# A change to a kernel

A Trainium2 kernel in Tile for eight cores. Each change is traced through the code before it is run; then its result is given, and at the end why.

## The inputs

From the reference program:

~~~python
D_MODEL = 1024
BATCH = 1
SEQ = 512
DEPTH = 2
N_META = 16
CHUNK = 128
PAD = (-N_META) % CHUNK
RET_HEADS = 4
RET_DK = 48
RET_DV = 96
RET_QK = RET_HEADS * RET_DK
RET_W = RET_HEADS * RET_DV
POOL_WINDOWS = (2, 4, 8, 16)
POOL_GROUP = 64
POOL_W = len(POOL_WINDOWS) * POOL_GROUP
FOX_HEADS = 6
FOX_DH = 64
FOX_W = FOX_HEADS * FOX_DH
D_MIX = RET_W + POOL_W + FOX_W
IN_SPLITS = (RET_QK, RET_QK, RET_W, RET_W, POOL_W, FOX_W, FOX_W, FOX_W, FOX_HEADS)
D_IN = sum(IN_SPLITS)
D_FF = -(-8 * D_MODEL // (3 * 256)) * 256
ROPE_BASE = 10000.0
LN_EPS = 1e-5
NEG_INF = -1e30
ALPHA = (2.0 * DEPTH) ** 0.25
BETA = (8.0 * DEPTH) ** -0.25
kernel_name = 'hymba_style_retention_pool_fox_deepnorm'
_drawn_inputs = setup_float32
def setup_float32(seed: int = 0) -> dict:
    key = jax.random.key(0)
    ks = jax.random.split(key, 20)
    f32 = jnp.float32
    x = jax.random.normal(ks[0], (BATCH, SEQ, D_MODEL), f32)
    meta = jax.random.normal(ks[1], (N_META, D_MODEL), f32)
    ln_emb_g = 1.0 + 0.01 * jax.random.normal(ks[2], (D_MODEL,), f32)
    ln_emb_b = 0.01 * jax.random.normal(ks[3], (D_MODEL,), f32)
    w_in = jax.random.normal(ks[4], (DEPTH, D_MODEL, D_IN), f32) * D_MODEL ** -0.5
    b_f = jax.random.uniform(ks[5], (DEPTH, FOX_HEADS), f32, 1.0, 4.0)
    ret_gn_g = 1.0 + 0.01 * jax.random.normal(ks[6], (DEPTH, RET_W), f32)
    pool_w = jax.random.normal(ks[7], (DEPTH, len(POOL_WINDOWS), POOL_GROUP, POOL_GROUP), f32) * POOL_GROUP ** -0.5
    pool_scale = 1.0 + 0.1 * jax.random.normal(ks[8], (DEPTH, POOL_W), f32)
    w_out = jax.random.normal(ks[9], (DEPTH, D_MIX, D_MODEL), f32) * (D_MIX ** -0.5) * BETA
    ln1_g = 1.0 + 0.01 * jax.random.normal(ks[10], (DEPTH, D_MODEL), f32)
    ln1_b = 0.01 * jax.random.normal(ks[11], (DEPTH, D_MODEL), f32)
    w_ffn1 = jax.random.normal(ks[12], (DEPTH, D_MODEL, D_FF), f32) * D_MODEL ** -0.5
    w_ffn3 = jax.random.normal(ks[13], (DEPTH, D_MODEL, D_FF), f32) * D_MODEL ** -0.5
    w_ffn2 = jax.random.normal(ks[14], (DEPTH, D_FF, D_MODEL), f32) * (D_FF ** -0.5) * BETA
    ln2_g = 1.0 + 0.01 * jax.random.normal(ks[15], (DEPTH, D_MODEL), f32)
    ln2_b = 0.01 * jax.random.normal(ks[16], (DEPTH, D_MODEL), f32)
    return {'x': x, 'meta': meta, 'ln_emb_g': ln_emb_g, 'ln_emb_b': ln_emb_b,
            'w_in': w_in, 'b_f': b_f, 'ret_gn_g': ret_gn_g, 'pool_w': pool_w,
            'pool_scale': pool_scale, 'w_out': w_out, 'ln1_g': ln1_g, 'ln1_b': ln1_b,
            'w_ffn1': w_ffn1, 'w_ffn3': w_ffn3, 'w_ffn2': w_ffn2,
            'ln2_g': ln2_g, 'ln2_b': ln2_b}
def setup_float32(seed=0):
    import zlib
    import numpy as np
    out = dict(_drawn_inputs(seed))
    spreads = {}
    factors = {'ln_emb_g': 5.024,
     'ln_emb_b': 5.38,
     'ret_gn_g': 8.0,
     'ln1_g': 3.896,
     'ln1_b': 3.778,
     'ln2_g': 3.724,
     'ln2_b': 3.998}
    for name, (base, spread) in spreads.items():
        noise = np.random.default_rng([zlib.crc32(name.encode()), seed]).standard_normal(out[name].shape)
        drawn = base * np.exp(spread * noise) if base else spread * noise
        out[name] = __import__('jax').numpy.asarray(drawn.astype(out[name].dtype))
    for name, factor in factors.items():
        out[name] = (out[name] * factor).astype(out[name].dtype)
    return out
def setup_inputs():
    return {k: jnp.asarray(v).astype(jnp.bfloat16) for k, v in setup_float32(0).items()}
~~~

## The kernel

This version passes the check below.

~~~python
import numpy as np
import ml_dtypes
from concourse import mybir
import concourse.bass as bass
BF = mybir.dt.bfloat16
HF = mybir.dt.float16
F32 = mybir.dt.float32
AF = mybir.ActivationFunctionType
OP = mybir.AluOpType
AX = mybir.AxisListType
D = 1024
NM = 16
L = 528
ALPHA = 4.0 ** 0.25
EPS = 1e-5
NEG = -1e30
OQR, OKR, OVR, OGR, OU, OQF, OKF, OVF, OFL = 0, 192, 384, 768, 1152, 1408, 1792, 2176, 2560
def input_shard_spec():
    S = ("core_a", "core_b", "hbm")
    return {
        "meta": (S, None),
        "w_ffn1": (None, None, S),
        "w_ffn3": (None, None, S),
        "w_ffn2": (None, S, None),
    }
def _pack(sections):
    off, o = {}, 0
    for name, a in sections:
        off[name] = (o, a.shape[-1])
        o += a.shape[-1]
    return off, o
def _consts():
    bf = ml_dtypes.bfloat16
    com = []
    com.append(("I16", np.eye(128, dtype=np.float32)))
    com.append(("aI", np.eye(128, dtype=np.float32) * ALPHA))
    com.append(("ones", np.full((128, 128), 1.0 / D, np.float32)))
    i = np.arange(128)
    cb = [("I", np.eye(128, dtype=np.float32))]
    cb.append(("cm", np.where(i[None, :] <= i[:, None], 0.0, NEG).astype(np.float32)))
    cb.append(("cmT", np.where(i[:, None] <= i[None, :], 0.0, NEG).astype(np.float32)))
    R = np.zeros((128, 128), np.float32)
    for b in (0, 64):
        for a in range(24):
            R[b + a, b + a + 24] = -1.0
            R[b + 24 + a, b + a] = 1.0
    com.append(("RT", np.ascontiguousarray(R.T)))
    inv = 10000.0 ** (-np.arange(24, dtype=np.float32) / 24)
    ang = np.arange(L, dtype=np.float32)[None, :] * inv[:, None]
    cos = np.zeros((128, L), np.float32)
    sin = np.zeros((128, L), np.float32)
    for b in (0, 24, 64, 88):
        cos[b:b + 24] = np.cos(ang)
        sin[b:b + 24] = np.sin(ang)
    com.append(("cos", cos))
    com.append(("sin", sin))
    Gm = np.zeros((128, 64), np.float32)
    Gm[0:48, 0:48] = 1.0 / 96
    Gm[64:112, 0:48] = 1.0 / 96
    com.append(("G", Gm))
    coff, cw = _pack(com)
    C = np.concatenate([a for _, a in com], 1).astype(np.float16)
    boff, bw = _pack(cb)
    CB = np.concatenate([a for _, a in cb], 1).astype(bf)
    per = []
    for r in range(8):
        s = []
        g = 1.0 - 2.0 ** (-5.0 - (r // 2))
        sc = 48.0 ** -0.5
        x = np.arange(512)[None, :].astype(np.float64)
        j = np.arange(128)[:, None].astype(np.float64)
        s.append(("DT", np.where(x >= j, g ** np.maximum(x - j, 0), 0.0) * sc))
        a = np.arange(L)[None, :].astype(np.float64)
        dm = np.where(a >= j, g ** np.maximum(a - j, 0), 0.0) * sc
        dm[16:] = 0
        s.append(("DTm", dm))
        def band(w):
            P = np.zeros((L, L))
            for t in range(L):
                lo = max(t + 1 - w, 0)
                P[t, lo:t + 1] = 1.0 / (t + 1 - lo)
                P[t, t] -= 1.0
            PT = P.T
            d = PT[16 + 128:16 + 256, 16 + 128:16 + 256]
            p = PT[16:16 + 128, 16 + 128:16 + 256]
            mp = np.zeros((128, 128)); mp[:16] = PT[0:16, 16:144]
            mm = np.zeros((128, 16)); mm[:16] = PT[0:16, 0:16]
            return d, p, mp, mm
        z = [np.zeros((128, 128))] * 3 + [np.zeros((128, 16))]
        b64 = z if r < 6 else band((8, 16)[r - 6])
        b16 = band(2 if r < 4 else 4)
        for nm, bb in (("B64", b64), ("B16", b16)):
            for q, arr in zip(("d", "p", "mp", "mm"), bb):
                s.append((nm + q, arr))
        qa = np.zeros((128, 4)); qa[:, 0:2] = 1.0; qa[:, 3] = -60000.0 if r >= 6 else 0.0
        s.append(("qa", qa))
        ca = np.zeros((128, 4)); ca[:, 2:4] = 1.0
        s.append(("ca", ca))
        poff, pw = _pack(s)
        per.append(np.concatenate([a for _, a in s], 1))
    P = np.stack(per).astype(np.float16)
    f = []
    jj, ii = np.meshgrid(i, i, indexing="ij")
    f.append(("U", np.where(jj <= ii, 1.0, 0.0)))
    f.append(("one", np.ones((128, 128))))
    f.append(("eps", np.full((128, 1), EPS)))
    e2 = np.full((128, 1), EPS); e2[112:] = 1.0
    f.append(("eps2", e2))
    ab = np.zeros((128, 1)); ab[112:] = 1.0
    f.append(("addb", ab))
    foff, fw = _pack(f)
    Fc = np.concatenate([a for _, a in f], 1).astype(np.float32)
    fp = np.zeros((8, 128, 2), np.float32); fp[6:, :, 0] = 1.0; fp[:6, :, 1] = 1.0
    return (C, coff, cw), (CB, boff, bw), (P, poff, pw), (Fc, foff, fw), fp
def kernel(tc, ins, outs):
    nc = tc.nc
    V, A, P, T, SP = nc.vector, nc.scalar, nc.gpsimd, nc.tensor, nc.sync
    ET = mybir.EngineType
    RG = [list(range(8))]
    (C, coff, cw), (CB, boff, bw), (PC, poff, pw), (FC, foff, fw), fpc = _consts()
    dC = nc.inline_tensor(C, "kc_common")
    dB = nc.inline_tensor(CB, "kc_bf16")
    dP = nc.inline_tensor(PC, "kc_percore")
    dF = nc.inline_tensor(FC, "kc_f32")
    dFp = nc.inline_tensor(fpc, "kc_ispool")
    with (
        tc.sbuf_pool(name="w", bufs=1) as wp,
        tc.sbuf_pool(name="act", bufs=1) as sp,
        tc.psum_pool(name="ps", bufs=1) as pp,
        nc.allow_non_contiguous_dma(reason="column slices"),
        nc.allow_low_precision(reason="16-bit working tiles"),
        tc.manual_schedule(engines={ET.PE, ET.Activation, ET.DVE, ET.SP}),
    ):
        def psum(tag, shape=(128, 512), dt=F32):
            n = {"pj": 4, "c0": 2, "c1": 2}[tag]
            return pp.tile(list(shape), dt, name="ps_" + tag, tag=tag, bufs=n)
        pid = SP.snap(SP.partition_id())
        xt = sp.tile([96, D], BF, name="xt")
        V.memset(xt[32:64, :], 0.0)
        xv = ins["x"][0].rearrange("(g r s) d -> g r s d", g=2, r=8)
        for gi in range(2):
            SP.dma_start(out=xt[64 * gi:64 * gi + 32, :], in_=xv[gi, bass.ds(pid, 1)].rearrange("o s d -> (o s) d"))
        cC = wp.tile([128, cw], HF, name="cC")
        cB = wp.tile([128, bw], BF, name="cB")
        cF = wp.tile([128, fw], F32, name="cF")
        cP = wp.tile([128, pw], HF, name="cP")
        ispt = wp.tile([128, 2], F32, name="ispt")
        vr = wp.tile([80, 128], BF, name="vrows")
        A.dma_start(out=cB[:], in_=dB[:, :])
        A.dma_start(out=xt[32:34, :], in_=ins["meta"][:, :])
        A.dma_start(out=cC[:, 0:128], in_=dC[:, 0:128])
        for q, nm in enumerate(("ln_emb_g", "ln_emb_b")):
            A.dma_start(out=vr[8 * q:8 * q + 8, :], in_=ins[nm].rearrange("(m p) -> m p", p=128))
        A.preload_act_table_set("natural_log_exp_and_others")
        epst = wp.tile([128, 1], F32, name="epst")
        V.memset(epst[:], EPS)
        half = SP.snap(pid % 2)
        oth = nc.s_assert_within(SP.snap(pid + 1 - 2 * half), 0, 7)
        isp = SP.snap((pid + 2) // 8)
        foxh = nc.s_assert_within(SP.snap(pid * (1 - isp) + 5 * isp), 0, 5)
        qoff = nc.s_assert_within(SP.snap(OQF + 64 * pid - isp * (OKF - OU + 64 * 4)), OU - 384, OKF - 64)
        pgrp = nc.s_assert_within(SP.snap(2 + isp * (pid - 6)), 2, 3)
        def cc(n):
            if n in boff:
                o, w = boff[n]
                return cB[:, o:o + w]
            o, w = coff[n]
            return cC[:, o:o + w]
        def cp(n):
            o, w = poff[n]
            return cP[:, o:o + w]
        def cf(n):
            o, w = foff[n]
            return cF[:, o:o + w]
        W = [{}, {}]
        def alloc_in(l):
            w = W[l]
            w["v"] = wp.tile([128, 8, 161], BF, name=f"wv{l}")
            w["t1"] = wp.tile([128, 8, 128], BF, name=f"wt1{l}")
            w["t2"] = wp.tile([128, 8, 112], BF, name=f"wt2{l}")
            w["gu"] = wp.tile([128, 8, 128], BF, name=f"wg{l}")
            P.memset(w["t2"][:, :, 48:64], 0.0)
            P.memset(w["gu"][:, :, 112:128], 0.0)
        sm = wp.tile([128, 2, 2], BF, name="sm")
        smf = wp.tile([128, 2, 2], F32, name="smf")
        pw = wp.tile([64, 2, 160], BF, name="pw")
        pF = wp.tile([64, 2, 80], HF, name="poolF")
        P.memset(sm[:], 0.0)
        def load_small():
            SP.dma_start(out=pw[:, :, 0:64], in_=ins["pool_w"][:, bass.ds(pgrp, 1)].rearrange("l o c d -> (o c) l d"))
            SP.dma_start(out=pw[:, :, 64:80], in_=ins["pool_w"][:, bass.ds(pid // 4, 1), :, bass.ds(16 * (pid % 4), 16)].rearrange("l o c d -> (o c) l d"))
            SP.dma_start(out=pw[:, :, 80:144], in_=ins["pool_scale"][:, bass.ds(64 * pgrp, 64)].unsqueeze(0).to_broadcast([64, 2, 64]))
            SP.dma_start(out=pw[:, :, 144:160], in_=ins["pool_scale"][:, bass.ds(16 * pid, 16)].unsqueeze(0).to_broadcast([64, 2, 16]))
            SP.dma_start(out=ispt[:], in_=dFp[bass.ds(pid, 1)].rearrange("o p f -> (o p) f"))
            SP.dma_start(out=sm[:, :, 0:1], in_=ins["b_f"][:, bass.ds(foxh, 1)].unsqueeze(0).to_broadcast([128, 2, 1]))
            SP.dma_start(out=sm[64:112, :, 1:2], in_=ins["ret_gn_g"][:, bass.ds(48 * pid, 48)].rearrange("l (p o) -> p l o", o=1))
        def load_in(l):
            w = W[l]
            wi = ins["w_in"][l].rearrange("(k p) c -> p k c", p=128)
            SP.dma_start(out=w["t1"][:, :, 0:64], in_=wi[:, :, bass.ds(qoff, 64)])
            SP.dma_start(out=w["t1"][:, :, 64:128], in_=wi[:, :, bass.ds(qoff + 384, 64)])
            SP.dma_start(out=w["gu"][:, :, 0:64], in_=wi[:, :, bass.ds(OU + 64 * (pid // 4), 64)])
            SP.dma_start(out=w["gu"][:, :, 64:112], in_=wi[:, :, bass.ds(OGR + 48 * pid, 48)])
        def load_in2(l):
            w = W[l]
            wi = ins["w_in"][l].rearrange("(k p) c -> p k c", p=128)
            SP.dma_start(out=w["v"][:, :, 0:64], in_=wi[:, :, bass.ds(OVF + 64 * foxh, 64)])
            SP.dma_start(out=w["v"][:, :, 64:112], in_=wi[:, :, bass.ds(OVR + 48 * oth, 48)])
            SP.dma_start(out=w["v"][:, :, 112:160], in_=wi[:, :, bass.ds(OVR + 48 * pid, 48)])
            SP.dma_start(out=w["v"][:, :, 160:161], in_=wi[:, :, bass.ds(OFL + foxh, 1)])
            if l == 0:
                load_small()
            SP.dma_start(out=w["t2"][:, :, 0:48], in_=wi[:, :, bass.ds(OQR + 48 * (pid // 2), 48)])
            SP.dma_start(out=w["t2"][:, :, 64:112], in_=wi[:, :, bass.ds(OKR + 48 * (pid // 2), 48)])
        def prep_small():
            V.tensor_copy(smf[:], sm[:])
            V.tensor_tensor(pF[:], pw[:, :, 0:80], pw[:, :, 80:160], OP.mult)
            V.tensor_scalar(pF[:, :, 0:64], pF[:, :, 0:64], ispt[0:64, 0:1], None, OP.mult)
        def prep_in(l):
            w = W[l]
            V.tensor_scalar(w["v"][:, :, 0:64], w["v"][:, :, 0:64], ispt[:, 1:2], None, OP.mult)
        def load_out(l, gate):
            w = W[l]
            wo = wp.tile([128, 8, D], BF, name=f"wo{l}")
            s = ins["w_out"][l]
            gate(wo[0:1, 0:1, 0:1])
            SP.dma_start(out=wo[0:64, 0:6, :], in_=s[640:1024, :].rearrange("(r p) d -> p r d", p=64))
            SP.dma_start(out=wo[0:64, 6:8, :], in_=s[512:640, :].rearrange("(r p) d -> p r d", p=64))
            SP.dma_start(out=wo[64:112, :, :], in_=s[0:384, :].rearrange("(r p) d -> p r d", p=48))
            SP.dma_start(out=wo[112:128, :, :], in_=s[384:512, :].rearrange("(r p) d -> p r d", p=16))
            w["o"] = wo
        def load_f13(l, gate):
            w = W[l]
            f1 = wp.tile([128, 8, 352], BF, name=f"f1{l}")
            f3 = wp.tile([128, 8, 352], BF, name=f"f3{l}")
            gate(f1[0:1, 0:1, 0:1])
            SP.dma_start(out=f1[:], in_=ins["w_ffn1"][l].rearrange("(k p) c -> p k c", p=128))
            SP.dma_start(out=f3[:], in_=ins["w_ffn3"][l].rearrange("(k p) c -> p k c", p=128))
            w["f1"], w["f3"] = f1, f3
        def load_f2(l, gate):
            w = W[l]
            f2 = wp.tile([128, 3, D], BF, name=f"f2{l}")
            gate(f2[0:1, 0:1, 0:1])
            SP.dma_start(out=f2[:, 0:2, :], in_=ins["w_ffn2"][l, 0:256, :].rearrange("(k p) c -> p k c", p=128))
            SP.dma_start(out=f2[0:96, 2, :], in_=ins["w_ffn2"][l, 256:352, :])
            w["f2"] = f2
        alloc_in(0)
        load_in(0)
        alloc_in(1)
        ST = []
        for l in range(2):
            s = {}
            s["kx"] = sp.tile([128, L], HF, name=f"kx{l}")
            s["qx"] = sp.tile([128, L], HF, name=f"qx{l}")
            s["kr"] = sp.tile([48, L], HF, name=f"kr{l}")
            s["qr"] = sp.tile([48, L], HF, name=f"qr{l}")
            s["vt"] = sp.tile([128, 5, 272], HF, name=f"vt{l}")
            s["fb"] = sp.tile([128, 5], F32, name=f"fb{l}")
            s["lf"] = sp.tile([128, 5], F32, name=f"lf{l}")
            s["ca"] = sp.tile([128, 5, 4], HF, name=f"ca{l}")
            s["qa"] = sp.tile([128, 5, 4], HF, name=f"qa{l}")
            P.memset(s["vt"][:, :, 64:128], 1.0)
            P.memset(s["vt"][:, :, 128:256].rearrange("p j (a b) -> p j a b", a=2)[:, :, :, 48:64], 0.0)
            P.memset(s["fb"][:], 1e4)
            P.memset(s["qx"][64:68, :], 1.0)
            ST.append(s)
        st = sp.tile([96, 2, 6], F32, name="bst")
        mv = sp.tile([96, 2], F32, name="bmv")
        for h in range(2):
            V.bn_stats(st[:, h, :], xt[:, 512 * h:512 * h + 512])
        V.bn_aggr(mv[:], st[:].rearrange("p a b -> p (a b)"))
        rs = sp.tile([96, 1], F32, name="rs0")
        A.activation(rs[:], mv[:, 1:2], AF.Ln, bias=epst[0:96])
        A.activation(rs[:], rs[:], AF.Exp, scale=-0.5)
        zt = sp.tile([96, D], HF, name="zt")
        V.tensor_scalar(zt[:], xt[:], mv[:, 0:1], rs[:, 0:1], OP.subtract, OP.mult)
        vec = wp.tile([128, 80], BF, name="vec")
        vp = psum("pj", (128, 16), BF)
        T.transpose(vp[:], vr[0:16, :], cc("I")[0:16, 0:16])
        A.copy(vec[:, 0:16], vp[:])
        tp = psum("pj", (128, 8, 96), HF)
        for m in range(8):
            T.transpose(tp[:, m, :], zt[:, 128 * m:128 * m + 128], cc("I16")[0:96, 0:96])
        def gb(i, n):
            return vec[:, 8 * i:8 * i + 8].unsqueeze(2).to_broadcast([128, 8, n])
        def allgather(src, n, g):
            full = sp.tile([128, 8, 8, n], HF, name="hfull", tag=f"hfull{g}", bufs=1)
            with tc.collective(replica_groups=RG, shared_outs=[full[:]], sems=1) as c:
                (rsem,) = c.sems
                inc = c.remote_dma_broadcast_einops(full[:], src[:], remote_sem=rsem, repeat="R p k f -> S p R k f")
                c.wait_inc(rsem, inc, acquire=[full[:]])
            return full
        def a2a(src, shape, tag, pat):
            dst = sp.tile(shape, HF, name="a2a_" + tag, tag="a2a_" + tag, bufs=1)
            with tc.collective(replica_groups=RG, shared_outs=[dst[:]], sems=1) as c:
                (rsem,) = c.sems
                inc = c.remote_dma_broadcast_einops(dst[:], src[:], remote_sem=rsem, rearrange=pat)
                c.wait_inc(rsem, inc, acquire=[dst[:]])
            return dst
        hown, hf = {}, {}
        for g in range(2):
            n = 34 if g == 0 else 32
            o = 0 if g == 0 else 64
            t1 = sp.tile([128, 8, n], HF, name="e1", tag="e1", bufs=2)
            h0 = sp.tile([128, 8, n], HF, name="hown", tag=f"hown{g}", bufs=3)
            V.tensor_tensor(t1[:], tp[:, :, o:o + n], gb(0, n), OP.mult)
            V.tensor_tensor(h0[:], t1[:], gb(1, n), OP.add)
            hown[g] = h0
            hf[g] = allgather(h0, n, g)
            if g == 0:
                V.tensor_copy(W[0]["v"][0:1, 0:1, 0:1], h0[0:1, 0:1, 0:1])
                load_in2(0)
                for q, nm in enumerate(("ln1_g", "ln1_b", "ln2_g", "ln2_b")):
                    A.dma_start(out=vr[16 + 16 * q:32 + 16 * q, :], in_=ins[nm].rearrange("l (m p) -> (l m) p", p=128))
                A.dma_start(out=cF[:], in_=dF[:, :])
        SP.dma_start(out=cC[:, 128:], in_=dC[:, 128:])
        SP.dma_start(out=cP[:], in_=dP[bass.ds(pid, 1)].rearrange("o p f -> (o p) f"))
        def init_masks():
            for l in range(2):
                V.tensor_copy(ST[l]["ca"][:], cp("ca").unsqueeze(1).to_broadcast([128, 5, 4]))
                V.tensor_copy(ST[l]["qa"][:], cp("qa").unsqueeze(1).to_broadcast([128, 5, 4]))
        def gate_on(t):
            def f(ap):
                V.tensor_copy(ap, t)
            return f
        def ln_a(g, X, n):
            xb = sp.tile([128, 8, 2, n], BF, name="xb", tag=f"xb{g}", bufs=1)
            A.activation(xb[:, :, 1, :], X, AF.Square)
            V.tensor_copy(xb[:, :, 0, :], X)
            return xb
        def ln_b(X, xb, n, gi, bi, out):
            stt = psum("pj", (128, 2, n))
            for m in range(8):
                T.matmul(stt[:], lhsT=cc("ones"), rhs=xb[:, m], start=(m == 0), stop=(m == 7))
            ms = sp.tile([128, n], F32, name="lms", tag="lms", bufs=2)
            V.tensor_copy(ms[:], stt[:, 0, :])
            v = sp.tile([128, n], F32, name="lv", tag="lv", bufs=2)
            V.tensor_tensor(v[:], ms[:], ms[:], OP.mult)
            V.tensor_tensor(v[:], stt[:, 1, :], v[:], OP.subtract)
            A.activation(v[:], v[:], AF.Ln, bias=epst[:])
            r = sp.tile([128, n], HF, name="lr", tag="lr", bufs=2)
            A.activation(r[:], v[:], AF.Exp, scale=-0.5)
            z = sp.tile([128, 8, n], HF, name="lz", tag="lz", bufs=2)
            V.tensor_tensor(z[:], X, ms[:].unsqueeze(1).to_broadcast([128, 8, n]), OP.subtract)
            V.tensor_tensor(z[:], z[:], r[:].unsqueeze(1).to_broadcast([128, 8, n]), OP.mult)
            V.tensor_tensor(z[:], z[:], gb(gi, n), OP.mult)
            V.tensor_tensor(out, z[:], gb(bi, n), OP.add)
        def ccols(j):
            return (0, 16) if j == 0 else (16 + 128 * (j - 1), 128)
        CY = 0.00045
        def chain(g):
            nc_ = 272 if g == 0 else 256
            c0 = 0 if g == 0 else 272
            xo = 16 if g == 0 else 0
            cols = slice(c0, c0 + nc_)
            js = [0, 1, 2] if g == 0 else [3, 4]
            pc = f"c{g}"
            for l in range(2):
                s, w = ST[l], W[l]
                H = hf[g]
                qx, kx, qa, ca, vt = s["qx"], s["kx"], s["qa"], s["ca"], s["vt"]
                hn = sp.tile([128, 8, 272], HF, name="hn", tag=f"hn{g}", bufs=1)
                for kk in range(0, 8, 4):
                    (A.copy if kk and g == 0 else V.tensor_copy)(hn[:, kk:kk + 4, xo:xo + 256].rearrange("p k (r s) -> p r k s", s=32), H[:, :, kk:kk + 4, 0:32])
                if g == 0:
                    V.tensor_copy(hn[:, :, 0:16].rearrange("p k (r s) -> p r k s", s=2), H[:, :, :, 32:34])
                if l == 0 and g == 1:
                    load_out(0, gate_on(H[0:1, 0:1, 0, 0:1]))
                    load_f13(0, gate_on(H[0:1, 0:1, 0, 0:1]))
                if l == 1 and g == 0:
                    prep_in(1)
                def proj(wt, m):
                    p = psum("pj", (128, 272))
                    for k in range(8):
                        r_ = hn[:, k, 0:nc_] if g == 0 else H[:, :, k, :]
                        T.matmul(p[0:m, 0:nc_], lhsT=wt[:, k, :], rhs=r_, start=(k == 0), stop=(k == 7))
                    return p
                p1 = proj(w["t1"], 128)
                V.tensor_copy(kx[0:64, cols], p1[64:128, 0:nc_])
                A.activation(qx[0:64, cols], p1[0:64, 0:nc_], AF.Copy, scale=0.125)
                yield 8 * 272 * CY, 0
                pg = proj(w["gu"], 128)
                uT = sp.tile([64, 272], HF, name="uT", tag=f"uT{g}", bufs=1)
                A.copy(uT[:, 0:nc_], pg[0:64, 0:nc_])
                gt = sp.tile([128, 272], F32, name="gt", tag="gt", bufs=2)
                A.activation(gt[64:128, 0:nc_], pg[64:128, 0:nc_], AF.Exp, scale=-1.0)
                V.tensor_scalar(gt[64:128, 0:nc_], gt[64:128, 0:nc_], 1e18, None, OP.min)
                A.activation(gt[64:128, 0:nc_], gt[64:128, 0:nc_], AF.Ln, bias=1.0)
                A.activation(gt[64:128, 0:nc_], gt[64:128, 0:nc_], AF.Exp, scale=-1.0)
                gate = sp.tile([128, 272], HF, name="gate", tag=f"gate{g}", bufs=1)
                if l == 0 and g == 0:
                    prep_small()
                    prep_in(0)
                V.scalar_tensor_tensor(gate[64:128, 0:nc_], pg[64:128, 0:nc_], smf[64:128, l, 1:2], gt[64:128, 0:nc_], OP.mult, OP.mult)
                yield 8 * 272 * CY, 0
                for j in js:
                    pv = psum("pj", (128, 177))
                    cj, wj = ccols(j)
                    for k in range(8):
                        T.matmul(pv[0:wj, 0:161], lhsT=hn[:, k, cj - c0:cj - c0 + wj], rhs=w["v"][:, k, :], start=(k == 0), stop=False, skip_group_check=True)
                    T.matmul(pv[0:wj, 0:64], lhsT=kx[0:64, cj:cj + wj], rhs=pF[:, l, 0:64], start=False, stop=False, skip_group_check=True)
                    T.matmul(pv[0:wj, 161:177], lhsT=uT[:, cj - c0:cj - c0 + wj], rhs=pF[:, l, 64:80], start=True, stop=True, skip_group_check=True)
                    V.tensor_scalar(s["fb"][0:wj, j:j + 1], pv[0:wj, 160:161], smf[0:wj, l, 0:1], None, OP.add)
                    V.tensor_copy(vt[0:wj, j, 0:64], pv[0:wj, 0:64])
                    A.copy(vt[0:wj, j, 128:256].rearrange("p (a b) -> p a b", a=2)[:, :, 0:48],
                           pv[0:wj, 64:160].rearrange("p (a b) -> p a b", a=2))
                    A.copy(vt[0:wj, j, 256:272], pv[0:wj, 161:177])
                j0, j1 = js[0], js[-1] + 1
                nj = j1 - j0
                fb = s["fb"]
                fa = sp.tile([128, 3], F32, name="fa", tag="fa", bufs=2)
                V.scalar_tensor_tensor(fa[:, 0:nj], fb[:, j0:j1], -1.0, fb[:, j0:j1], OP.mult, OP.max)
                A.activation(fa[:, 0:nj], fa[:, 0:nj], AF.Exp, scale=-1.0)
                A.activation(fa[:, 0:nj], fa[:, 0:nj], AF.Ln, bias=1.0)
                V.scalar_tensor_tensor(s["lf"][:, j0:j1], fb[:, j0:j1], 0.0, fa[:, 0:nj], OP.min, OP.subtract)
                yield nj * 8 * 200 * CY, 0
                p2 = proj(w["t2"], 112)
                qk = sp.tile([112, 272], HF, name="qk", tag=f"qk{g}", bufs=1)
                A.copy(qk[:, 0:nc_], p2[0:112, 0:nc_])
                yield 8 * 272 * CY, 0.3
                if l == 0 and g == 0:
                    init_masks()
                    vp2 = psum("pj", (128, 80), BF)
                    T.transpose(vp2[:], vr[:], cc("I")[0:80, 0:80])
                    A.copy(vec[:, 16:80], vp2[:, 16:80])
                cs = psum("pj", (128, 8))
                T.matmul(cs[:, j0:j1], lhsT=cf("U"), rhs=s["lf"][:, j0:j1], start=True, stop=False)
                mats = []
                for sh in range(1, 5):
                    lo, hi = max(j0, sh), j1
                    if lo < hi:
                        mats.append((lo, hi, sh))
                for q, (lo, hi, sh) in enumerate(mats):
                    T.matmul(cs[:, lo:hi], lhsT=cf("one"), rhs=s["lf"][:, lo - sh:hi - sh], start=False, stop=(q == len(mats) - 1))
                V.tensor_scalar(ca[:, j0:j1, 0], cs[:, j0:j1], -1.0, None, OP.mult)
                V.scalar_tensor_tensor(ca[:, j0:j1, 1], cs[:, j0:j1], -1.0, ca[:, j0:j1, 0], OP.mult, OP.subtract)
                pr = psum("pj", (112, 272))
                T.matmul(pr[:, 0:nc_], lhsT=cc("RT")[0:112, 0:112], rhs=qk[:, 0:nc_], start=True, stop=True)
                ra = sp.tile([112, 272], HF, name="ra", tag="ra", bufs=2)
                rb = sp.tile([112, 272], HF, name="rb", tag="rb", bufs=2)
                V.tensor_tensor(ra[:, 0:nc_], qk[:, 0:nc_], cc("cos")[0:112, cols], OP.mult)
                V.tensor_tensor(rb[:, 0:nc_], pr[:, 0:nc_], cc("sin")[0:112, cols], OP.mult)
                V.tensor_tensor(s["qr"][:, cols], ra[0:48, 0:nc_], rb[0:48, 0:nc_], OP.add)
                V.tensor_tensor(s["kr"][:, cols], ra[64:112, 0:nc_], rb[64:112, 0:nc_], OP.add)
                yield 0.3, 0.2
                cr = psum("pj", (128, 272))
                for j in js:
                    cj, wj = ccols(j)
                    T.matmul(cr[64:68, cj - c0:cj - c0 + wj], lhsT=ca[0:wj, j, :], rhs=cc("I")[0:wj, 0:wj], start=True, stop=True)
                A.copy(kx[64:68, cols], cr[64:68, 0:nc_])
                yield 0.15, 0.5
                qmeta = g == 0 and l == 0
                qjs = ([0] if qmeta else []) + ([1, 2] if g == 0 else [3, 4])
                i0 = ccols(qjs[0])[0]
                i1 = 272 if g == 0 else 528
                ni = i1 - i0
                kjs = [0, 1, 2] if g == 0 else [0, 1, 2, 3, 4]
                for j in qjs:
                    cj, wj = ccols(j)
                    end = cj + wj
                    lo = 16 if end > 512 else 0
                    S = psum("pj", (128, 512))
                    T.matmul(S[0:wj, 0:end - lo], lhsT=qx[0:66, cj:end], rhs=kx[0:66, lo:end], start=True, stop=False)
                    T.matmul(S[0:wj, cj - lo:end - lo], lhsT=cc("I")[0:wj, 0:wj], rhs=cc("cm")[0:wj, 0:wj], start=False, stop=True)
                    if lo:
                        S2 = psum("pj", (128, 16))
                        T.matmul(S2[:], lhsT=qx[0:66, cj:end], rhs=kx[0:66, 0:16], start=True, stop=True)
                        mm = sp.tile([128, 2], F32, name="mm", tag="mm", bufs=2)
                        V.tensor_reduce(mm[:, 1:2], S2[:], AX.X, OP.max)
                        V.tensor_reduce(mm[:, 0:1], S[:, 0:end - lo], AX.X, OP.max)
                        V.tensor_reduce(qa[0:wj, j, 2:3], mm[:], AX.X, OP.max, negate=True)
                    else:
                        V.tensor_reduce(qa[0:wj, j, 2:3], S[0:wj, 0:end], AX.X, OP.max, negate=True)
                of = psum(pc, (128, 272))
                orr = psum(pc, (128, 272))
                def ret_scores(j):
                    cj, wj = ccols(j)
                    lo = max(cj, i0)
                    n = i1 - lo
                    Sr = psum("pj", (128, 272))
                    T.matmul(Sr[0:wj, 0:n], lhsT=s["kr"][:, cj:cj + wj], rhs=s["qr"][:, lo:i1], start=True, stop=True)
                    rt = sp.tile([128, 272], HF, name="rt", tag=f"rt{g}", bufs=5)
                    dt = cp("DTm")[0:16, lo:i1] if j == 0 else cp("DT")[:, lo - cj:i1 - cj]
                    V.tensor_tensor(rt[0:wj, 0:n], Sr[0:wj, 0:n], dt, OP.mult)
                    return rt
                def fox_scores(j):
                    cj, wj = ccols(j)
                    lo = max(cj, i0)
                    n = i1 - lo
                    diag = cj >= i0
                    Sp = psum("pj", (128, 272))
                    T.matmul(Sp[0:wj, 0:n], lhsT=kx[0:68, cj:cj + wj], rhs=qx[0:68, lo:i1], start=True, stop=not diag)
                    if diag:
                        T.matmul(Sp[0:wj, 0:wj], lhsT=cc("I")[0:wj, 0:wj], rhs=cc("cmT")[0:wj, 0:wj], start=False, stop=True)
                    pt = sp.tile([128, 272], HF, name="pt", tag=f"pt{g}", bufs=3)
                    A.activation(pt[0:wj, 0:n], Sp[0:wj, 0:n], AF.Exp)
                    return pt
                def pv_mm(acc, c_, t, j, first):
                    cj, wj = ccols(j)
                    lo = max(cj, i0)
                    T.matmul(acc[:, lo - i0:ni], lhsT=vt[0:wj, j, c_:c_ + 128], rhs=t[0:wj, 0:i1 - lo], start=first, stop=False, skip_group_check=True)
                rts = [ret_scores(j) for j in kjs]
                yield 0.2 * len(qjs) + 0.1 * len(kjs), 0.7
                mr = psum("pj", (128, 272))
                for j in qjs:
                    cj, wj = ccols(j)
                    T.matmul(mr[64:68, cj - i0:cj - i0 + wj], lhsT=qa[0:wj, j, :], rhs=cc("I")[0:wj, 0:wj], start=True, stop=True)
                A.copy(qx[64:68, i0:i1], mr[64:68, 0:ni])
                for q, j in enumerate(kjs):
                    pv_mm(orr, 128, rts[q], j, q == 0)
                bands = []
                for j in qjs:
                    if j == 0:
                        bands.append((j, 0, 16, "mm"))
                    elif j == 1:
                        bands += [(j, 0, 16, "mp"), (j, 1, 128, "d")]
                    else:
                        bands += [(j, j - 1, 128, "p"), (j, j, 128, "d")]
                for q, (j, kj, kw, nm) in enumerate(bands):
                    cj, wj = ccols(j)
                    T.matmul(orr[96:128, cj - i0:cj - i0 + wj], lhsT=vt[0:kw, kj, 240:272], rhs=cp("B16" + nm)[0:kw, 0:wj],
                             start=False, stop=q == len(bands) - 1, skip_group_check=True)
                ob = sp.tile([128, 272], HF, name="ob", tag=f"ob{g}", bufs=1)
                os2 = sp.tile([128, 272], BF, name="os2", tag=f"os2{g}", bufs=1)
                V.tensor_copy(ob[:, 0:ni], orr[:, 0:ni])
                A.activation(os2[:, 0:ni], orr[:, 0:ni], AF.Square)
                yield 0.12 * len(kjs) + 0.35, 0
                pts = {}
                for q, j in enumerate(kjs):
                    pts[j] = fox_scores(j)
                    if q:
                        pv_mm(of, 0, pts[kjs[q - 1]], kjs[q - 1], q == 1)
                    yield 0.25, 0.3
                pv_mm(of, 0, pts[kjs[-1]], kjs[-1], False)
                for q, (j, kj, kw, nm) in enumerate(bands):
                    cj, wj = ccols(j)
                    T.matmul(of[0:64, cj - i0:cj - i0 + wj], lhsT=vt[0:kw, kj, 0:64], rhs=cp("B64" + nm)[0:kw, 0:wj],
                             start=False, stop=q == len(bands) - 1, skip_group_check=True)
                n = 34 if qmeta else 32
                src = sp.tile([128, 8, n], HF, name="osrc", tag=f"osrc{g}", bufs=1)
                xq = 16 if qmeta else 0
                me = psum("pj", (128, 272))
                e2 = psum("pj", (128, 272))
                T.matmul(me[64:128, 0:ni], lhsT=cc("G"), rhs=ob[:, 0:ni], start=True, stop=True)
                T.matmul(e2[64:128, 0:ni], lhsT=cc("G"), rhs=os2[:, 0:ni], start=True, stop=True)
                v = sp.tile([128, 272], F32, name="gv", tag="gv", bufs=2)
                ll = sp.tile([64, 272], F32, name="ll", tag="ll", bufs=2)
                hs = slice(64, 128)
                A.activation(v[hs, 0:ni], me[hs, 0:ni], AF.Square)
                V.tensor_tensor(v[hs, 0:ni], e2[hs, 0:ni], v[hs, 0:ni], OP.subtract)
                A.activation(ll[:, 0:ni], of[64:128, 0:ni], AF.Ln, bias=ispt[64:128, 0:1])
                A.activation(v[hs, 0:ni], v[hs, 0:ni], AF.Ln, bias=cf("eps2")[hs])
                rr = sp.tile([128, 272], HF, name="rr", tag="rr", bufs=2)
                A.activation(rr[hs, 0:ni], v[hs, 0:ni], AF.Exp, scale=-0.5)
                A.activation(ll[:, 0:ni], ll[:, 0:ni], AF.Exp, scale=-1.0)
                z = sp.tile([128, 272], HF, name="gz", tag="gz", bufs=2)
                V.tensor_tensor(z[hs, 0:ni], ob[hs, 0:ni], me[hs, 0:ni], OP.subtract)
                V.tensor_tensor(z[hs, 0:ni], z[hs, 0:ni], rr[hs, 0:ni], OP.mult)
                go = i0 - c0
                r32 = lambda ap: ap.rearrange("p (r s) -> p r s", s=32)
                r2 = lambda ap: ap.rearrange("p (r s) -> p r s", s=2)
                V.scalar_tensor_tensor(src[hs, :, 0:32], r32(gate[hs, go + xq:go + xq + 256]), cf("addb")[hs],
                                       r32(z[hs, xq:xq + 256]), OP.add, OP.mult)
                V.tensor_tensor(src[0:64, :, 0:32], r32(of[0:64, xq:xq + 256]), r32(ll[:, xq:xq + 256]), OP.mult)
                if qmeta:
                    V.scalar_tensor_tensor(src[hs, :, 32:34], r2(gate[hs, 0:16]), cf("addb")[hs], r2(z[hs, 0:16]), OP.add, OP.mult)
                    V.tensor_tensor(src[0:64, :, 32:34], r2(of[0:64, 0:16]), r2(ll[:, 0:16]), OP.mult)
                ot = a2a(src, [128, 8, n], f"o{g}", "R p S f -> S p R f")
                yield 0.12 + 0.1 + 0.25, 4.5
                X = psum(pc, (128, 8, n))
                T.matmul(X[:], lhsT=cc("aI"), rhs=hown[g][:, :, 0:n], start=True, stop=False, skip_group_check=True)
                for m in range(8):
                    for r in range(8):
                        T.matmul(X[:, m, :], lhsT=w["o"][:, r, 128 * m:128 * m + 128], rhs=ot[:, r, :],
                                 start=False, stop=(r == 7), skip_group_check=True)
                if l == 0 and g == 0:
                    load_f2(0, gate_on(ot[0:1, 0:1, 0:1]))
                xb = ln_a(g, X[:], n)
                yield 2.5, 0.5
                h1 = sp.tile([128, 8, n], HF, name="hown", tag=f"hown{g}", bufs=3)
                ln_b(X[:], xb, n, 2 + l, 4 + l, h1[:])
                hown[g] = h1
                h1f = allgather(h1, n, g)
                yield 0.25, 5.0
                if l == 0 and g == 0:
                    w_gate = gate_on(h1f[0:1, 0:1, 0, 0:1])
                    w_gate(W[1]["t1"][0:1, 0:1, 0:1])
                    load_in(1)
                    load_in2(1)
                if l == 0 and g == 1:
                    load_out(1, gate_on(h1f[0:1, 0:1, 0, 0:1]))
                N = 8 * n
                gT = sp.tile([128, 3, 272], BF, name="gT", tag=f"gT{g}", bufs=1)
                for t in range(3):
                    mw = 128 if t < 2 else 96
                    pa = psum("pj", (128, 272))
                    pb = psum("pj", (128, 272))
                    for wt, p in ((w["f1"], pa), (w["f3"], pb)):
                        for k in range(8):
                            T.matmul(p[0:mw, 0:N], lhsT=wt[:, k, 128 * t:128 * t + mw], rhs=h1f[:, :, k, :], start=(k == 0), stop=(k == 7))
                    e = sp.tile([128, 272], F32, name="fe", tag="fe", bufs=2)
                    A.activation(e[0:mw, 0:N], pa[0:mw, 0:N], AF.Exp, scale=-1.0)
                    V.tensor_scalar(e[0:mw, 0:N], e[0:mw, 0:N], 1e18, None, OP.min)
                    A.activation(e[0:mw, 0:N], e[0:mw, 0:N], AF.Ln, bias=1.0)
                    sg = sp.tile([128, 272], BF, name="fs", tag="fs", bufs=3)
                    A.activation(sg[0:mw, 0:N], e[0:mw, 0:N], AF.Exp, scale=-1.0)
                    V.tensor_tensor(sg[0:mw, 0:N], pa[0:mw, 0:N], sg[0:mw, 0:N], OP.mult)
                    V.tensor_tensor(gT[0:mw, t, 0:N], pb[0:mw, 0:N], sg[0:mw, 0:N], OP.mult)
                    yield 16 * 272 * CY, 0 if t < 2 else 1.5
                yp = sp.tile([128, 8, 8, n], HF, name="yp", tag=f"yp{g}", bufs=1)
                for m in range(8):
                    py = psum("pj", (128, 8, n))
                    for t in range(3):
                        mw = 128 if t < 2 else 96
                        T.matmul(py[:], lhsT=w["f2"][0:mw, t, 128 * m:128 * m + 128], rhs=gT[0:mw, t, 0:N], start=(t == 0), stop=(t == 2))
                    (A.copy if m % 2 else V.tensor_copy)(yp[:, :, m, :], py[:])
                rc = a2a(yp, [128, 8, 8, n], f"y{g}", "R p S k f -> S p R k f")
                yield 24 * 272 * CY, 3.0
                if l == 0 and g == 0:
                    load_f13(1, gate_on(rc[0:1, 0:1, 0, 0:1]))
                if l == 0 and g == 1:
                    load_f2(1, gate_on(rc[0:1, 0:1, 0, 0:1]))
                X = psum(pc, (128, 8, n))
                T.matmul(X[:], lhsT=cc("aI"), rhs=hown[g][:, :, 0:n], start=True, stop=False)
                for r in range(8):
                    T.matmul(X[:], lhsT=cc("I"), rhs=rc[:, r], start=False, stop=(r == 7))
                xb = ln_a(g, X[:], n)
                yield 9 * 272 * CY, 0.5
                h2 = sp.tile([128, 8, n], HF, name="hown", tag=f"hown{g}", bufs=3)
                ln_b(X[:], xb, n, 6 + l, 8 + l, h2[:])
                hown[g] = h2
                if l == 0:
                    hf[g] = allgather(h2, n, g)
                    yield 0.25, 5.0
            y = hown[g]
            ty = psum("pj", (32, 8, 128), HF)
            for m in range(8):
                T.transpose(ty[:, m, :], y[:, m, :], cc("I16"))
            yt = sp.tile([32, D], BF, name="yt", tag="yt", bufs=1)
            V.tensor_copy(yt[:], ty[:].rearrange("p a b -> p (a b)"))
            fin = sp.tile([32, 8, D], BF, name="fin", tag="fin", bufs=1)
            with tc.collective(replica_groups=RG, shared_outs=[fin[:]], sems=1) as c:
                (rsem,) = c.sems
                inc = c.remote_dma_broadcast_einops(fin[:], yt[:], remote_sem=rsem, repeat="R p f -> S p R f")
                c.wait_inc(rsem, inc, acquire=[fin[:]])
            SP.dma_start(out=outs[0][0, 256 * g:256 * g + 256, :].rearrange("(r s) d -> s r d", s=32), in_=fin[:])
            yield 0.5, 0
        gens = {0: chain(0), 1: chain(1)}
        ready = {0: 0.0, 1: 1.6}
        pe = 0.0
        while gens:
            i = min(gens, key=lambda q: (max(ready[q], pe), ready[q]))
            try:
                p_, l_ = next(gens[i])
            except StopIteration:
                del gens[i]
                continue
            pe = max(ready[i], pe) + p_
            ready[i] = pe + l_
~~~

## The check

Each version is built for the chip and then run in the instruction-level simulator with its race detector on. The run must end, and the outputs must be finite and agree with the reference within bounds. A version can fail by a data race, a semaphore race, a deadlock, NaN or inf, wrong values, a read of memory that it has not written, or a refusal by the build. The simulator fills memory that was never written with NaN and refuses most reads of bytes that still belong to an earlier tile. Tile gives a tile its slot at its first write; tiles of one tag take their slots in the order in which the code first writes them, while other ready work may be reordered; a deadlock over slots is found when the kernel is built. The race detector takes semaphore waits and drains, with what follows from them, as order. Queue order serves between TensorE's matmuls and transposes, except in the row-tile case below; on another engine it does not order a compute instruction's write after an earlier compute instruction's read, whatever the distance. It also counts as data races, when nothing orders them, two engines on one PSUM bank and 32-partition quadrant, reads included; two matmuls from different row tiles of one tiling mode into one bank and quadrant; and two Pool instructions in which different Q7 cores both read or both write the same 16 partitions, the cores being counted from each operand's start partition. A wait on an engine's compute instruction covers its earlier compute instructions. Most reads of SBUF or PSUM bytes last written under another tensor's name are refused, padding included.

## Change 1, to the kernel above

~~~diff
--- before.py
+++ after.py
@@ -649,7 +649,7 @@
         ready = {0: 0.0, 1: 1.6}
         pe = 0.0
         while gens:
-            i = min(gens, key=lambda q: (max(ready[q], pe), ready[q]))
+            i = min(gens, key=lambda q: (max(ready[q], pe), 1-q))
             try:
                 p_, l_ = next(gens[i])
             except StopIteration:
~~~

### Trace

1. One hunk, in the host-side loop `while gens:`. The second component of the selection key changes from `ready[q]` to `1-q`. When both chains have the same `max(ready[q], pe)`, chain 1 now goes first. No tile, tag, semaphore or shape changes directly. What changes is the emission order of the two generators, and hence the program order Tile takes its dependencies from.

2. The order matters because chain 1 uses work emitted only by chain 0, including `prep_small()`, `prep_in(0)`, `init_masks()`, `load_f2(0, ...)`, `load_in(1)`, `prep_in(1)`, columns 0..271 of `kx` and `kr`, and the blocks j = 0..2 of `lf` and `vt`. Does every such writer still precede its reader? The costs need a hand run. `8 * 272 * CY` is 0.979.

3. First trips, with segments numbered by yield.
 - Chain 0 runs s1 (pe 0.979) and s2 (pe 1.958); `prep_small()` and `prep_in(0)` are emitted.
 - Tie at 1.958: chain 1 runs s1 (2.938). The old key chose it too, because 1.6 is less than 1.958.
 - Tie at 2.938: the old key chose chain 0; the new one chooses chain 1 for s2 (3.917).
 - Tie: chain 1 s3, cost 2·0.72 (5.357). Tie: chain 1 s4 (6.336, ready 6.636).
 - Chain 0 s3, cost 2.16 (8.496). Tie: chain 1 s5 (8.796, ready 8.996).
 - Chain 0 s4 (9.775, ready 10.075). Chain 1 s6 starts at 9.775, before chain 0 s5.

4. Chain 1 s2 and s3 read `smf`, `pF` and the scaled `w["v"]`. All are written by chain 0 s2, which precedes them. This closes.

5. Chain 1 s5 reads `lf[:, lo - sh:hi - sh]`, reaching columns 0 to 3. Chain 0 s3 has written 0..2 at its `s["lf"][:, j0:j1]` line, and chain 1 s3 has written 3 and 4. This closes for layer 0.

6. Chain 1 s5 writes `ca[:, j0:j1, 0]` and `ca[:, j0:j1, 1]` for j = 3, 4. Who writes columns 2 and 3? Only `V.tensor_copy(ST[l]["ca"][:], cp("ca")...)` in `init_masks()`. That call sits under `if l == 0 and g == 0:` after chain 0's s4 yield, so it belongs to chain 0 s5. The allocation loop memsets `vt`, `fb` and part of `qx`, never `ca`.

7. Chain 1 s6 issues `T.matmul(cr[64:68, ...], lhsT=ca[0:wj, j, :], ...)` for j = 3, 4, reading all four columns. By step 3 this precedes chain 0 s5. Could Tile reorder the init ahead of it? Tile orders by recorded program accesses: the later whole-tile copy is a write after this read and after chain 1's writes, so it must follow them. Columns 2 and 3 are therefore read with no earlier writer. `ca` is a one-slot tile under its own name, so the bytes are fresh. This is a certain read of unwritten memory on all eight cores.

8. The fault spreads. `cr` reaches `kx[64:68, cols]`. Chain 0 s5 then runs (10.375), and its copy also zeroes `ca` columns 0 and 1 of j = 3, 4, after they were used. Chain 1 s7 starts at 10.425, before chain 0 s6 at 11.325. Its `S` matmul reads `kx[0:66, lo:end]`, whose rows 64 and 65 in columns 0..271 are written only by chain 0's `A.copy(kx[64:68, cols], ...)`. That is a second unwritten read.

9. Does a missing dictionary entry stop the build earlier? `w["o"]`, `w["f1"]` and `w["f3"]` are set in chain 1 s1. `w["f2"]` is set when chain 0 reaches its X segment, near 21.7; chain 1 first uses it near 41.7. For layer 1, `load_out(1)` comes near 33.9, `load_f2(1)` near 47.6 and `load_f13(1)` near 54.7, all before use. No key is missing.

10. Could slots deadlock? `pj` tiles are produced and consumed inside a segment; across yields only `of` and `X` hold PSUM, in the per-chain tags `c0` and `c1`. Each segment emits its consumers as before, so no cycle appears.

11. Layer 1 repeats the fault. Chain 1 starts near 56.9, while chain 0 is ready at 61.53. Chain 1 s3 uses `W[1]["v"]` before `prep_in(1)`, and its s5 reads `ST[1]["lf"]` columns 0..2 before chain 0 writes them.

12. Weighing: the `ca` read in chain 1 s6 is met first and is fixed by program order on any schedule. Its bytes are NaN fill, so NaN would follow downstream, but the primary event is the read of never-written memory. The forecast is a failure by an unwritten read, with NaN as the nearest alternative label.

Verdict before the run: it reads memory that it has not written, or goes out of bounds (chance of passing: 2 in 100).

### Result

The version read memory that it had not written, or went out of bounds.

~~~text
concourse.bass_interp.WorkerFailure: Worker process crashed during simulation: 1 (exit code 1), 2 (exit code 1), 3 (exit code 1), 4 (exit code 1), 5 (exit code 1), 6 (exit code 1), 7 (exit code 1), 8 (exit code 1)
Worker 1 raised RuntimeError: Attempt to read data for sbuf tensor ca0_261 (id: 33) accessed memory that's partially uninitialized
(The other workers' errors are in this exception's `raised`, and on stderr.)
~~~

## Trying a fix

Step 7 names this fault: `ca0_261` is layer 0's `ca`, whose columns 2 and 3 chain 1 s6 reads before `init_masks()`. Steps 8 and 11 add `kx`, `W[1]["v"]` and `lf`. One repair must therefore hold chain 1 behind chain 0's shared writers in both layers.

~~~diff
--- before.py
+++ after.py
@@ -648,7 +648,9 @@
         gens = {0: chain(0), 1: chain(1)}
         ready = {0: 0.0, 1: 1.6}
+        done = {0: 0, 1: 0}
         pe = 0.0
         while gens:
-            i = min(gens, key=lambda q: (max(ready[q], pe), 1-q))
+            near = [q for q in gens if q == 0 or 0 not in gens or done[1] < done[0] + 2 * (done[0] > 11)]
+            i = min(near, key=lambda q: (max(ready[q], pe), 1-q))
             try:
                 p_, l_ = next(gens[i])
@@ -658,2 +660,3 @@
             pe = max(ready[i], pe) + p_
             ready[i] = pe + l_
+            done[i] += 1
~~~

Chain 1 s5 now follows chain 0 s5, and s7 follows chain 0 s7. Past segment 11 the allowance of 2 matches chain 1's two extra `pts` segments, so layer 1's writers also come first. In the other direction, `load_out(1)` and `load_f2(1)` come in chain 1 s17 and s21, before chain 0 s33 and s38. No tile or slot is added. The remaining risk is a race that the new interleaving exposes. Chance of passing: 90 in 100.

The patched version passed the check.

The pass confirms that this order leaves no unwritten read and no race that the check sees; no chip run was made. The patch cures the fault but adds more order than needed. At 3.917 chain 1 s3 waits for chain 0 s3, though its inputs from chain 0 exist since s2; at 34.97 its s18 likewise waits. Chain 1 thus loses those ties. The early limit and the later allowance were not tested apart.

## Why change 1 failed

The deciding rule is the checker's written-bytes rule. Tile takes dependencies from program order, so a later copy cannot supply an earlier read. Before the change, `ready[q]` chose chain 0 at the 2.938 tie, and `init_masks()` was emitted at 8.496, ahead of chain 1's fourth segment.

A chip would be harmed (not run): stale bytes in place of the ones would pass through `cr` into the scores.

The trace in hindsight. The forecast was right, and steps 6 and 7 decided it. The failing run stopped before step 8's `kx` rows and step 11's layer 1 reads, so it does not test those.

The patched version closes them by its emission order. Chain 0 s6 comes at 10.075 and chain 1's seventh segment at 11.625. In layer 1, `prep_in(1)` comes at 55.59 and chain 1's s25, the first to read the scaled weights, at 61.67. Chain 0 s23 fills the `lf` columns before chain 1 s27 reads them at 65.37.

To carry over. When a change alters how generators that share tiles are interleaved at trace time, replay the selection by its costs and check that each write in one generator whose value the other reads, one-time initialisations included, is emitted before the read that needs it.
